# A change to a kernel

A Trainium2 kernel in raw Bass. Each change is traced through the code before it is run; then its result is given, and at the end why.

## The inputs

From the reference program:

~~~python
D_MODEL = 1024
BATCH = 1
SEQ = 256
DEPTH = 2
EPS = 1e-6
NEG_INF = -1e30
HEAD_DIM = 64
ATT_HEADS = 8
ATT_WIDTH = ATT_HEADS * HEAD_DIM
MOBA_BLOCK = 256
MOBA_TOPK = 3
MOBA_Q_CHUNK = 32
ROPE_THETA = 10000.0
CONV_WIDTH = 256
CONV_GROUPS = 4
CONV_KERNEL = 31
GLA_HEADS = 4
GLA_DK = 64
GLA_DV = 64
GLA_KWIDTH = GLA_HEADS * GLA_DK
GLA_VWIDTH = GLA_HEADS * GLA_DV
GLA_GATE_RANK = 16
GLA_TAU = 16.0
GLA_CHUNK = 64
MIX_WIDTH = ATT_WIDTH + CONV_WIDTH + GLA_VWIDTH
IN_WIDTH = 3 * ATT_WIDTH + 2 * CONV_WIDTH + 2 * GLA_KWIDTH + 2 * GLA_VWIDTH + GLA_GATE_RANK
D_FF = 2816
FFN_RES = 0.5
N_MOD = 9
DEPTH_2 = 4
N_MIXERS = 3
MEM_LEN = 256
DA_HEADS = 8
DA_QK_DIM = 64
DA_V_DIM = 2 * DA_QK_DIM
Q_BLOCK = 128
REL_BUCKETS = 32
REL_MAX_DIST = 128
HG_EXPAND = 128
HG_HEADS = D_MODEL // HG_EXPAND
HG_V_DIM = D_MODEL // HG_HEADS
HG_CHUNK = 64
SG_CHUNK = 128
SG_GROUPS = 8
SG_WIDTH = D_MODEL
SG_GROUP_DIM = SG_WIDTH // SG_GROUPS
CA_HEADS = 4
CA_HEAD_DIM = D_MODEL // CA_HEADS
def setup_inputs(seed=0):
    out = dict(first_inputs(seed))
    for name, value in second_inputs(seed + 1).items():
        if name != "x":
            out[name + "_2"] = value
    return out
def setup_inputs(seed=0):
    import zlib
    import numpy as np
    out = dict(_drawn_inputs(seed))
    spreads = {}
    factors = {'ffn1_norm': 2.807,
     'q_norm': 8.0,
     'k_norm': 8.0,
     'conv_b': 2.83,
     'conv_norm_g': 2.887,
     'conv_norm_b': 5.801,
     'gla_gate_b': 5.476,
     'gla_out_norm': 5.093,
     'ffn2_norm': 3.195,
     'norm_cross_2': 8.0,
     'norm_mem_2': 8.0,
     'norm_final_2': 2.819,
     'da_lk1_2': 3.573,
     'da_lk2_2': 6.297,
     'da_subln_2': 3.188,
     'hg_lower_bounds_2': 5.121,
     'hg_onorm_2': 6.033,
     'sg_vnorm_2': 8.0}
    for name, (base, spread) in spreads.items():
        noise = np.random.default_rng([zlib.crc32(name.encode()), seed]).standard_normal(out[name].shape)
        drawn = base * np.exp(spread * noise) if base else spread * noise
        out[name] = __import__('jax').numpy.asarray(drawn.astype(out[name].dtype))
    for name, factor in factors.items():
        out[name] = (out[name] * factor).astype(out[name].dtype)
    return out
~~~

## The kernel

This version passes the check below. Parts that the changes do not touch are left out, as marked.

~~~python
from contextlib import ExitStack
import numpy as np
import concourse.bass as bass
from concourse import mybir
F32 = mybir.dt.float32
F32R = mybir.dt.float32r
I32 = mybir.dt.int32
ALU = mybir.AluOpType
ACT = mybir.ActivationFunctionType
AX = mybir.AxisListType
P = 128
D = 1024
KT = D // P
S = 256
ST = S // P
DEPTH1 = 2
DEPTH2 = 4
DFF = 2816
STEPS = DFF // 256
# ... lines 20 to 22 left out
SLOTS = 4
UNIT = 2048
AHEAD = SLOTS - 1
# ... lines 26 to 34 left out
for _name, _n in (("ident", 128), ("ones", 128), ("block", 128), ("rope", 128), ("causal", 384),
# ... lines 36 to 40 left out
def shape_constants():
    c = np.zeros((P, N_CONST), np.float32)
    def put(name, a):
        at, n = CONST[name]
# ... lines 45 to 49 left out
    rope = np.zeros((P, P))
    for m in range(P):
        if m % HD < HD // 2:
            rope[m + HD // 2, m] = -1.0
        else:
            rope[m - HD // 2, m] = 1.0
    put("rope", rope)
# ... lines 57 to 83 left out
    at = 0
# ... lines 85 to 91 left out
_rows(1, (("norm_mix_2", 32), ("norm_cross_2", 32), ("norm_ffn_2", 32), ("da_subln_2", 2),
          ("hg_onorm_2", 1), ("q_norm", 2), ("k_norm", 2), ("gla_out_norm", 2)))
_rows(2, (("ada_b0", 72),))
_rows(3, (("ada_b1", 72),))
class Stage:
# ... lines 97 to 103 stand in the diff
        self.reads, self.modnorm, self.units, self.src = reads, modnorm, units, src
# ... lines 105 to 111 stand in the diff
        self.what, self.cols, self.token_major = what, cols, token_major
class Plan:
    def __init__(self):
        self.stream = []
        self.slot = 0
        self.uses = [0] * SLOTS
        self.reads = [0] * SLOTS
        self.stages = []
    def unit(self, src, size, what, cols=256, token_major=False, bank=True):
        s = self.slot
        u = Unit(len(self.stream), s, self.uses[s], self.reads[s], what, cols, token_major, bank)
# ... lines 123 to 125 left out
        self.slot = (s + 1) % SLOTS
        return u
    def columns(self, w, c0, n, what, token_major=False, cols=256, bank=True):
        view = w.rearrange("(k p) m -> p k m", p=P)
        return [self.unit(view[:, :, c0 + 256 * i:c0 + 256 * i + cols], KT * cols, (what, i), cols, token_major, bank)
                for i in range(n)]
    def ffn(self, w_in, w_out):
        self.slot = 0
        a_view = w_in.rearrange("(k p) m -> p k m", p=P)
        st = Stage(kind="ffn", uses=list(self.uses), reads=list(self.reads), pos=len(self.stream))
# ... lines 136 to 143 left out
        self.slot = 2
        self.slot = 0
        for j in range(1, STEPS):
            ab(j)
            out(j - 1)
        self.slot = 2
        out(STEPS - 1)
        self.slot = 0
        return st
def build(nc, a, out):
    ctx = ExitStack()
    with ctx:
# ... lines 156 to 160 left out
        whi = sb("whi", [P, SLOTS, UNIT], F32R)
        wlo = sb("wlo", [P, SLOTS, UNIT], F32R)
        x = sb("x", [P, KT, S])
        hhi = sb("hhi", [P, KT, S], F32R)
        hlo = sb("hlo", [P, KT, S], F32R)
        mhi = sb("mhi", [P, KT, S], F32R)
        mlo = sb("mlo", [P, KT, S], F32R)
# ... lines 168 to 171 left out
        mods = sb("mods", [P, 2 * N_MOD * KT])
        gain = sb("gain", [P, KT])
        scale_out = sb("scale_out", [P, KT])
        silu_c = sb("silu_c", [P, KT])
        taps = sb("taps", [P, DEPTH1, 2, CONV_K])
        rstd = sb("rstd", [P, 2, S])
        cs = sb("cs", [P, 2, S])
        gate_w = sb("gate_w", [P, DEPTH1, S])
        lower = sb("lower", [P, 2, KT])
# ... lines 181 to 183 left out
        ps = ctx.enter_context(nc.psum_tensor("ps", [P, 8, 512], F32))
# ... lines 185 to 190 left out
        def col(name, i=0, n=1):
            tile, at = ROWS[name]
            return vec[:, tile, at + i:at + i + n]
# ... lines 194 to 201 left out
        norm_x = work(0, KT, S)
        silu_a, product = work(2048, 2, S), work(2560, 2, S)
        tok = work(2048, ST, D)
        ada_acc, ada_raw = work(3584, 4, 256), work(4608, ADA_BUFS, KT, 256)
# ... lines 206 to 235 left out
        xk, xv, xq = work(2048, KT, S), work(4096, ST, D), work(6144, KT, S)
# ... lines 237 to 240 left out
        used = [sem(f"unit_used{i}") for i in range(SLOTS)]
        read = [sem(f"bank_read{i}") for i in range(SLOTS)]
        q = {n: sem(n) for n in (
# ... lines 244 to 246 left out
            "ffn_out norm_sq norm_ss norm_ln norm_rs norm_gain norm_t norm_hi norm_lo "
# ... lines 248 to 259 left out
        PRO = Lane("pro_v", "vec cols line pos ang sin_a sin_b sin_c sin_d sin_e sin_f sin cos_a cos_b cos_c "
# ... lines 261 to 264 left out
        plan = Plan()
        stages = plan.stages
        tally = dict.fromkeys("norm modnorm ffn gn heads masked pairs tree rope project out diff".split(), 0)
# ... lines 268 to 271 left out
        def norm(name, i, ready, bank, mod=None, source=None):
            st = Stage(kind="norm", i=take("norm"), gain=(name, KT * i), ready=ready, bank=bank, mod=mod,
                       source=source, free=last_use[0], pos=len(plan.stream), reads=list(plan.reads),
                       modnorm=take("modnorm", mod is not None))
            stages.append(st)
            return st
        def project(name, units, src="h", l=0):
            if src == "h":
                last_use[0] = units[-1]
            stages.append(Stage(kind="project", units=units, src=src, name=name, l=l, free=()))
            return units
        def out_project(w, mod=None):
            units = plan.columns(w, 0, 4, "out")
            last_use[0] = units[-1]
            stages.append(Stage(kind="out", mixer=stages[-1], units=units, mod=mod, i=take("out")))
            return [(read[u.slot], u.read + 1) for u in units]
        def ffn(w_in, w_out, mod=None, ada=None):
            st = plan.ffn(w_in, w_out)
            st.i, st.mod, st.ada = take("ffn"), mod, ada
            last_use[0] = Unit(0, 1, plan.uses[1] - 1, 0, None)
            stages.append(st)
            return [(q["x_new"], 4 * st.i + p + 1) for p in range(4)]
        stages.append(Stage(kind="prologue"))
        norm("norm_mem_2", 0, [(q["tok_copied"], p + 1) for p in range(4)], 4, source="mem")
        stages.append(Stage(kind="start"))
        ready = [(q["tok_copied"], p + 5) for p in range(4)]
        for l in range(DEPTH1):
            norm("ffn1_norm", l, ready, 2, mod=(l, 0))
            ready = ffn(a["ffn1_w_in"][l], a["ffn1_w_out"][l], mod=(l, 0), ada=((8, (4, 4) + 8 * (2,)), (52, 10 * (2,)))[l])
            norm("mix_norm", l, ready, 2, mod=(l, 1))
            w = a["mix_w_in"][l]
            units = plan.columns(w, 2816, 1, "c_r") + plan.columns(w, 2960, 1, "c_g", cols=P)
            units += plan.columns(w, 2304, 1, "c_k") + plan.columns(w, 2048, 1, "c_q")
            units += plan.columns(w, 1536, 1, "conv_a") + plan.columns(w, 1792, 1, "conv_g")
            units += plan.columns(w, 0, 2, "mq", bank=False) + plan.columns(w, 512, 2, "mk", bank=False)
            units += plan.columns(w, 2560, 1, "c_v", token_major=True)
            units += plan.columns(w, 1024, 2, "mv", token_major=True)
            last_use[0] = units[-1]
            stages.append(Stage(kind="mix1", l=l, units=units, last=units[-1], gn=take("gn", 5), heads=take("heads", 8),
                                masked=take("masked", 8), pairs=take("pairs", 4), tree=take("tree"),
                                rope=take("rope", 4)))
            ready = out_project(a["mix_w_out"][l], mod=(l, 1))
            norm("ffn2_norm", l, ready, 4, mod=(l, 2))
            ready = ffn(a["ffn2_w_in"][l], a["ffn2_w_out"][l], mod=(l, 2), ada=(32, 10 * (2,)) if l == 0 else None)
        for i in range(DEPTH2):
            norm("norm_mix_2", i, ready, 2)
            j = i // 3
            if i % 3 == 0:
                w = a["da_w_in_2"][j]
                units = project("diff", plan.columns(w, 0, 4, "dq") + plan.columns(w, D, 4, "dk")
                                + plan.columns(w, 2 * D, 4, "dv", token_major=True))
                stages.append(Stage(kind="diff", j=j, layer=i, units=units, last=units[-1], n=take("diff"),
# ... lines 324 to 326 left out
            elif i % 3 == 1:
                w = a["hg_w_in_2"][j]
                units = project("hgrn", plan.columns(w, 0, 4, "hq") + plan.columns(w, D, 4, "hf")
                                + plan.columns(w, 2 * D, 4, "hv", token_major=True))
                tree = take("tree")
                stages.append(Stage(kind="tree8", units=units, tree=tree))
                gate = project("hgate", plan.columns(w, 3 * D, 4, "hgate"))
                stages[-1].free = [(q["level_cp"], LEVELS * tree + 8)]
                stages.append(Stage(kind="hgrn_out", units=gate, last=gate[-1], tree=tree, gn=take("gn", 4)))
                w_out = a["hg_w_out_2"][j]
            else:
                w = a["sg_w_in_2"][j]
                units = project("sgu", plan.columns(w, 0, 4, "su") + plan.columns(w, D, 4, "sv", token_major=True))
                stages.append(Stage(kind="sgu", units=units, last=units[-1]))
# ... lines 341 to 348 stand in the diff
                                pairs=take("pairs", 4)))
            ready = out_project(a["ca_w_o_2"][i])
            norm("norm_ffn_2", i, ready, 4)
            ready = ffn(a["ffn_w_gu_2"][i], a["ffn_w_down_2"][i])
        norm("norm_final_2", 0, ready, 2, source="final")
        stages.append(Stage(kind="final"))
        current = None
        for st in stages:
            if st.kind == "norm" and st.source is None:
                current = st.i
            st.h = current
        n_norms = sum(st.kind == "norm" for st in stages)
        n_stream = len(plan.stream)
# ... lines 362 to 369 left out
        def product_of(u):
            return used[u.slot], u.use + 1
        def split_ahead(split):
            at = [0]
            last = {}
            def ahead(pos, far=AHEAD):
                while at[0] < n_stream and at[0] <= pos + far:
                    s, use, _, size = plan.stream[at[0]]
                    if last.get(s, -1) >= max(pos, 0):
                        return
                    split(s, use, size)
                    last[s] = at[0]
                    at[0] += 1
            return ahead
        def tiles4(v, cols, keep=slice(None)):
            return v.rearrange("p (c t) -> p c t", t=cols)[:, keep, :]
        def ffn_pos(st, j):
            base = st.pos + 2 + 4 * (j - 1)
            return (st.pos, st.pos + 1, None, None) if j == 0 else (base, base + 1, base + 2, base + 3)
# ... lines 389 to 411 left out
        def _(sp):
# ... lines 413 to 415 left out
            def stream(upto):
                while sent[0] < min(upto, n_stream):
                    s, use, src, size = plan.stream[sent[0]]
# ... lines 419 to 429 left out
                    else:
                        load(landed[s], dst.rearrange("p (k m) -> p k m", k=KT), src)
# ... lines 432 to 443 left out
            for st in stages:
                if st.kind == "prologue":
# ... lines 446 to 462 left out
                    for n, name in enumerate(("da_lq1_2", "da_lk1_2", "da_lq2_2", "da_lk2_2")):
# ... lines 464 to 477 left out
                elif st.kind == "ffn":
                    stream(st.pos + 2)
                    if st.ada:
                        u, per = st.ada
                        stream(st.pos + 2 + 4)
                        if st.i:
                            sp.wait_ge(q["norm_lo"], 8 * (st.h + 1))
                        for j in range(STEPS - 1):
                            stream(st.pos + 2 + 4 * min(j + 1, STEPS - 1))
# ... lines 487 to 489 left out
                    stream(st.pos + 2 + 4 * (STEPS - 1) + 2)
                elif st.kind in ("project", "mix1", "out"):
                    if st.kind == "project" and st.name == "diff":
                        d = next(t for t in stages if t.kind == "diff" and t.units is st.units)
                        sp.wait_ge(q["ffn_lo"], STEPS * (3 + d.layer) + 1)
# ... lines 495 to 498 left out
                    if st.kind == "project" and st.name == "sgu":
                        sp.wait_ge(q["ffn_lo"], STEPS * 5 + 1)
                        load(q["aux_in"], s_w, a["sg_w_s_2"][0].rearrange("g t s -> t g s"))
                        load(q["aux_in"], s_bias, a["sg_b_s_2"][0].partition_broadcast(P))
                    stream(st.units[-1].pos + 1)
                elif st.kind == "final":
# ... lines 505 to 510 left out
        def _(pool):
            nc.gpsimd.memset(gate_w[96:128, :, :], 0.0).then_inc(q["pro_s"], 1)
            for s, use, _, size in plan.stream:
# ... lines 514 to 516 left out
                if use > 0:
                    pool.wait_ge(used[s], use)
# ... lines 519 to 521 left out
        def _(act):
            f = nc.scalar.activation
            def round_hi(s, use, size):
                act.wait_ge(landed[s], 16 * (use + 1))
                if use > 0:
                    act.wait_ge(used[s], use)
                f(whi[:, s, 0:size], raw[:, s, 0:size], ACT.Copy).then_inc(hi_done[s], 1)
            ahead = split_ahead(round_hi)
            def prologue(st):
                for p in range(4):
                    act.wait_ge(q["tok_turned"], p + 1)
                    f(x[:, 2 * p:2 * p + 2, :], ps[:, 4 + p, :], ACT.Copy).then_inc(q["tok_copied"], 1)
                act.wait_ge(*PRO.at(0, "vec"))
                f(silu_c[:, :], col("c", 0, KT), ACT.Silu).then_inc(q["c_ready"], 1)
# ... lines 536 to 543 left out
            def start(st):
                for p in range(4):
                    act.wait_ge(q["tok_turned"], 4 + p + 1)
                    act.wait_ge(q["norm_t"], 8)
                    act.wait_ge(q["norm_sq"], 4)
                    f(x[:, 2 * p:2 * p + 2, :], ps[:, 4 + p, :], ACT.Copy).then_inc(q["tok_copied"], 1)
                ahead(-1)
            def log_exp_tables():
                nc.scalar.preload_act_table_set("natural_log_exp_and_others")
# ... lines 553 to 559 stand in the diff
                for p in range(4):
                    act.wait_ge(*st.ready[p])
                    f(norm_x[:, 2 * p:2 * p + 2, :], x[:, 2 * p:2 * p + 2, :], ACT.Square).then_inc(q["norm_sq"], 1)
                act.wait_ge(q["norm_ss"], i + 1)
                f(rstd[:, 0, :], ps[:, st.bank, 0:S], ACT.Ln, bias=eps, scale=1.0 / D).then_inc(q["norm_ln"], 1)
                act.wait_ge(q["norm_ln"], i + 1)
                f(rstd[:, 1, :], rstd[:, 0, :], ACT.Exp, scale=-0.5).then_inc(q["norm_rs"], 1)
                if st.source == "final":
                    return
                if st.free and st.source is None:
                    act.wait_ge(used[st.free.slot], st.free.use + 1)
                hi = mhi if st.source == "mem" else hhi
                for k in range(KT):
                    act.wait_ge(q["norm_t"], 8 * i + k + 1)
                    if st.mod is None:
                        f(hi[:, k, :], norm_x[:, k, :], ACT.Copy).then_inc(q["norm_hi"], 1)
                    else:
# ... lines 577 to 582 stand in the diff
                    ahead(pa)
                    act.wait_ge(used[0], st.uses[0] + j + 1)
                    if st.reads[1] + j > 0:
                        act.wait_ge(read[1], st.reads[1] + j)
                    f(silu_a, ps[:, 0, :], ACT.Silu).then_inc(read[0], 1)
                    ahead(pb)
                    if j:
                        ahead(o1)
                    act.wait_ge(read[1], st.reads[1] + j + 1)
# ... lines 592 to 598 stand in the diff
                "conv_g": (ACT.Sigmoid, 1.0, lambda i: conv_sig),
                "dq": (ACT.Copy, 0.125, lambda i: dq[:, 2 * i:2 * i + 2, :]),
                "dk": (ACT.Copy, 1.0, lambda i: dk[:, 2 * i:2 * i + 2, :]),
                "hq": (ACT.Silu, 1.0, lambda i: hq[:, 2 * i:2 * i + 2, :]),
                "hgate": (ACT.Silu, 1.0, lambda i: h_gate[:, 2 * i:2 * i + 2, :]),
# ... lines 604 to 609 stand in the diff
                ahead(u.pos)
                name, i = u.what
                if name not in COPIES and name != "hf":
                    return
                act.wait_ge(*product_of(u))
# ... lines 615 to 621 left out
            def project(st):
                for u in st.units:
                    take_out(u)
# ... lines 625 to 633 left out
            def exp_rows(J, src, dst, bias, total):
                for n, (a_, b_) in enumerate(zip(src, dst)):
                    m = f(b_, a_, ACT.Exp, bias=bias[:, n:n + 1], accum_out=total[:, n:n + 1])
                m.then_inc(q["exped"], 1)
            def mix1(st):
                us = st.units
                GA = 4 * st.l
                for n, u in enumerate(us):
                    take_out(u)
                    if n == 5:
                        log_exp_tables()
                        act.wait_ge(q["gate_v"], 2 * st.l + 1)
                        for t in range(2):
                            m = f(gate_abs[:, t, :], ps[:, 7, 256 * t:256 * t + 256], ACT.Abs,
                                  bias=col("gla_gate_b", 2 * st.l + t))
                        m.then_inc(q["gate_s"], 1)
                        for k, (func, scale, bias) in enumerate(((ACT.Exp, -1.0, None), (ACT.Ln, 1.0, const("one")))):
                            act.wait_ge(q["gate_s"], GA + k + 1)
                            kw = {} if bias is None else {"bias": bias}
# ... lines 653 to 661 left out
                    if 7 <= n <= 10:
                        ahead(us[n + 1].pos)
# ... lines 664 to 673 left out
                for t in range(2):
                    m = f(conv_y[:, t, :], conv_y[:, t, :], ACT.Silu, bias=col("conv_norm_b", 2 * st.l + t))
# ... lines 676 to 678 left out
                act.wait_ge(used[st.last.slot], st.last.use + 1)
                f(hhi[:, 4:6, :], conv_y, ACT.Copy).then_inc(q["conv_hi"], 1)
                for j in range(8 + 3):
# ... lines 682 to 687 left out
                    if 1 <= j <= 8:
# ... lines 689 to 692 left out
                        f(m_pt[:, (j - 1) % 2, :], ps[:, 6, 0:384], ACT.Copy).then_inc(q["turned"], 1)
                    if j >= 4 and j % 2 == 0:
                        pair = (j - 4) // 2
                        act.wait_ge(q["values_mm"], st.heads + j - 2)
                        f(hhi[:, pair, :], ps[:, (7, 3)[pair % 2], 0:S], ACT.Copy).then_inc(q["values_hi"], 1)
# ... lines 698 to 701 left out
                f(hhi[:, 6:8, :], m_t[:, 0, :], ACT.Copy).then_inc(q["tree_hi"], 1)
            def diff(st):
                for j in range(8 + 5):
# ... lines 705 to 717 left out
                    if 1 <= j <= 8:
# ... lines 719 to 721 left out
                        f(d_pt[:, (j - 1) % 2, :], ps[:, 6, 0:384], ACT.Copy).then_inc(q["turned"], 1)
                    if j >= 5 and j % 2:
                        root(g, 2, 2 * HD, d_rs)
                    if j >= 6 and j % 2 == 0:
                        act.wait_ge(q["gn_out"], g + 1)
                        if pair == 0:
                            act.wait_ge(used[st.last.slot], st.last.use + 1)
                        f(hhi[:, 2 * pair:2 * pair + 2, :], d_sq, ACT.Copy).then_inc(q["values_hi"], 1)
            def hgrn_out(st):
                log_exp_tables()
                for pair in range(4):
# ... lines 733 to 739 left out
                    if pair == 0:
                        act.wait_ge(used[st.last.slot], st.last.use + 1)
                    f(hhi[:, 2 * pair:2 * pair + 2, :], h_sq, ACT.Copy).then_inc(q["tree_hi"], 1)
            def sgu(st):
# ... lines 744 to 753 left out
                for p in range(4):
                    act.wait_ge(q["sgu_v"], SG_V + 2 * p + 2)
                    if p == 0:
                        act.wait_ge(used[st.last.slot], st.last.use + 1)
                    f(hhi[:, 2 * p:2 * p + 2, :], s_t[:, p % 2, :], ACT.Copy).then_inc(q["sgu_hi"], 1)
            def cross(st):
                for j in range(4 + 3):
# ... lines 761 to 768 left out
                    if 1 <= j <= 4:
# ... lines 770 to 772 left out
                        f(x_pt[:, (j - 1) % 2, :], ps[:, 6, :], ACT.Copy).then_inc(q["turned"], 1)
                    if j >= 3:
                        h = j - 3
                        act.wait_ge(q["values_mm"], st.heads + h + 1)
                        if h == 0:
                            act.wait_ge(used[st.last.slot], st.last.use + 1)
                        f(hhi[:, 2 * h:2 * h + 2, :], ps[:, (7, 3)[h % 2], :], ACT.Copy).then_inc(q["values_hi"], 1)
# ... lines 780 to 782 left out
            def final(st):
# ... lines 784 to 794 left out
        def _(dve):
            v = nc.vector
            stt, tt, ts = v.scalar_tensor_tensor, v.tensor_tensor, v.tensor_scalar
            def take_lo(s, use, size):
# ... lines 799 to 801 left out
                if use > 0:
                    dve.wait_ge(used[s], use)
                tt(wlo[:, s, 0:size], raw[:, s, 0:size], whi[:, s, 0:size].bitcast(F32),
                   ALU.subtract).then_inc(lo_done[s], 1)
            ahead = split_ahead(take_lo)
# ... lines 807 to 809 left out
            def prologue(st):
                dve.wait_ge(q["rows_turned"], 1)
                for t, n in enumerate((128, 105, 72, 72)):
# ... lines 813 to 818 left out
                pro("cols", v.tensor_copy(bias_cols[0:BUCKETS, :], ps[0:BUCKETS, 1, 128:136]))
                dve.wait_ge(q["misc_turned"], 2)
                pro("line", v.tensor_copy(bias_line[0:8, :], ps[0:8, 0, 0:384]))
                pro("pos", v.tensor_copy(angle, pos_i))
# ... lines 823 to 828 left out
                for name, dst, shift in (("sin", turned_sin, 0.0), ("cos", turned_cos, 0.25)):
# ... lines 830 to 832 left out
                    pro(name + "_d", stt(dst, turns, -t1, angle, ALU.mult, ALU.add))
                    pro(name + "_e", stt(dst, turns, -t2, dst, ALU.mult, ALU.add))
                    pro(name + "_f", stt(dst, turns, -t3, dst, ALU.mult, ALU.add))
# ... lines 836 to 847 left out
                for j in range(2):
                    ts(lam[:, 12 + j:13 + j], col("da_subln_2", j), 1.0 - LAM_INIT[j], None, ALU.mult)
                pro("cols_s", ts(lam[:, 14:16], col("q_norm", 0, 2), 0.125, None, ALU.mult))
                bounds = col("hg_lower_bounds_2", 0, 32).rearrange("p (n k) -> p n k", n=4)
# ... lines 852 to 854 left out
                pro("mx_d", tt(lb[:, 4:8, :], bounds, lb[:, 0:1, :].broadcast_to([P, 4, KT]), ALU.subtract))
# ... lines 856 to 866 left out
            def ada_pair(u, s=0):
# ... lines 868 to 872 left out
                for k in range(KT):
                    for c in range(2):
# ... lines 875 to 877 left out
                        else:
                            dve.wait_ge(q["ada_sum"], 8 * u + 2 * k + c - 1)
                            m = stt(acc, w, silu_c[:, k:k + 1], acc, ALU.mult, ALU.add)
# ... lines 881 to 889 left out
            def start(st):
                dve.wait_ge(q["c_ready"], 1)
                dve.wait_ge(q["tok_turned"], 8)
                for u in range(0, 8, 2):
                    ada_pair(u, u // 2 % 2)
                ada_columns(0, 8, 1)
# ... lines 896 to 902 stand in the diff
                    l, n = st.mod
                    sc = 72 * l + 8 * (3 * n + 1)
                    dve.wait_ge(q["norm_t"], 8 * i)
                    stt(gain[:, :], mods[:, sc:sc + 8], 1.0, col(name, at, KT), ALU.add, ALU.mult)\
# ... lines 907 to 919 stand in the diff
                        shift = mods[:, c:c + 1]
# ... lines 921 to 926 stand in the diff
                    pa, pb, o0, o1 = ffn_pos(st, j)
                    ahead(pb)
                    dve.wait_ge(read[0], st.reads[0] + j + 1)
                    dve.wait_ge(used[1], st.uses[1] + j + 1)
                    if lo0 + j > 0:
                        dve.wait_ge(q["ffn_lo"], lo0 + j)
                    tt(product, silu_a, rows2(ps[:, 1, :]), ALU.mult).then_inc(read[1], 1)
                    ahead(o1 if j else pb + 1)
                    dve.wait_ge(q["ffn_hi"], lo0 + j + 1)
                    tt(glo[:, :, :], product, ghi[:, :, :].bitcast(F32), ALU.subtract).then_inc(q["ffn_lo"], 1)
                    if st.ada and j < STEPS - 1:
# ... lines 938 to 944 stand in the diff
                if st.mod:
                    l, n = st.mod
                    c = 72 * l + 8 * (3 * n + 2)
                    if 4 * st.i > 0:
                        dve.wait_ge(q["x_new"], 4 * st.i)
                    ts(scale_out[:, :], mods[:, c:c + 8], 0.5, None, ALU.mult).then_inc(q["ffn_scale"], 1)
                    dve.wait_ge(q["ffn_scale"], st.i + 1)
                for p in range(4):
                    if p < 3:
                        dve.wait_ge(q["ffn_out"], 3 * st.i + p + 1)
                    else:
                        dve.wait_ge(used[3], st.uses[3] + STEPS)
                    if st.mod:
                        for t in range(2):
                            k = 2 * p + t
                            m = stt(x[:, k, :], ps[:, 4 + p, 256 * t:256 * t + 256], scale_out[:, k:k + 1], x[:, k, :],
                                    ALU.mult, ALU.add)
# ... lines 962 to 968 stand in the diff
                    dve.wait_ge(*product_of(u))
                    if st.mod:
                        l, k3 = st.mod
                        for t in range(2):
                            k = 2 * n + t
                            c = 72 * l + 8 * (3 * k3 + 2) + k
                            m = stt(x[:, k, :], ps[:, u.slot, 256 * t:256 * t + 256], mods[:, c:c + 1], x[:, k, :],
# ... lines 976 to 984 left out
            def take_out(u):
                ahead(u.pos)
# ... lines 987 to 996 left out
            def project(st):
                for u in st.units:
                    take_out(u)
            def scaled(g, src, gain_col, dst, rs):
                dve.wait_ge(q["gn_rs"], g + 1)
                stt(dst, src, gain_col, rs, ALU.mult, ALU.mult).then_inc(q["gn_out"], 1)
# ... lines 1003 to 1006 left out
            def up(st, L, Q, K, F):
# ... lines 1008 to 1012 left out
                elif L > 1:
# ... lines 1014 to 1017 left out
                    first = fv[:, :, 0, 0:1].broadcast_to([P, n, m])
                    second = fv[:, :, 1, 0:1].broadcast_to([P, n, m])
                    tt(qv[:, :, 1, :], qv[:, :, 1, :], first, ALU.mult).then_inc(q["level_up"], 1)
# ... lines 1021 to 1025 left out
            def keep_level(st, L, A, heads, source):
# ... lines 1027 to 1029 left out
                for h in range(heads):
                    src = source(h, L)
# ... lines 1032 to 1043 left out
            def mix1(st):
# ... lines 1045 to 1047 left out
                def taps_on(n):
                    for _ in range(n):
# ... lines 1050 to 1054 left out
                        if j == 0:
                            m = ts(conv_acc[:, t, :], h, w, col("conv_b", 2 * l + t), ALU.mult, ALU.add)
                        else:
                            dve.wait_ge(q["taps_v"], base + tap[0] - 1)
                            m = stt(conv_acc[:, t, :], h, w, conv_acc[:, t, :], ALU.mult, ALU.add)
                        m.then_inc(q["taps_v"], 1)
                        tap[0] += 1
                def rope(b):
# ... lines 1063 to 1065 left out
                    dve.wait_ge(q["rope_mm"], st.rope + b + 1)
                    if st.rope + b > 0:
                        dve.wait_ge(q["rope_done"], st.rope + b)
# ... lines 1069 to 1073 left out
                for n, u in enumerate(us):
# ... lines 1075 to 1092 left out
                    if 8 <= n <= 11:
                        b = n - 8
                        if st.rope + b > 1:
                            dve.wait_ge(q["rope_done"], st.rope + b - 1)
# ... lines 1097 to 1105 left out
                stt(conv_acc, rows2(ps[:, 5, :]), -1.0 / HD, conv_acc, ALU.mult, ALU.add).then_inc(q["conv_v"], 1)
# ... lines 1107 to 1114 left out
                tt(hlo[:, 4:6, :], conv_y, hhi[:, 4:6, :].bitcast(F32), ALU.subtract).then_inc(q["conv_lo"], 1)
# ... lines 1116 to 1118 left out
                def source(h, L):
# ... lines 1120 to 1159 left out
            def diff(st):
                dve.wait_ge(q["aux_in"], (16, 64)[st.n])
                for j in range(8 + 5):
# ... lines 1163 to 1189 left out
                    if j >= 6 and j % 2 == 0:
# ... lines 1191 to 1195 left out
                        tt(hlo[:, 2 * pair:2 * pair + 2, :], rows2(d_sq),
                           hhi[:, 2 * pair:2 * pair + 2, :].bitcast(F32), ALU.subtract).then_inc(q["values_lo"], 1)
            def tree8(st):
                dve.wait_ge(q["mix_f"], MIX_F[0] + 16 + 4)
                def source(h, L):
                    return ps[:, 4 - 4 * (L % 2) + h // 2, 256 * (h % 2):256 * (h % 2) + 256]
                for L in range(LEVELS):
                    up(st, L, hq, hk, hf)
                    if L:
                        keep_level(st, L - 1, h_A, 8, source)
                keep_level(st, LEVELS - 1, h_A, 8, source)
            def hgrn_out(st):
                for pair in range(4):
                    g, n = st.gn + pair, tree_base(st.tree) + pair
                    scaled(g, ps[:, 4 + pair % 2, :], col("hg_onorm_2"), h_sq, h_rs)
# ... lines 1211 to 1216 left out
                    tt(hlo[:, 2 * pair:2 * pair + 2, :], rows2(h_sq), hhi[:, 2 * pair:2 * pair + 2, :].bitcast(F32),
                       ALU.subtract).then_inc(q["tree_lo"], 1)
            def sgu(st):
# ... lines 1220 to 1229 left out
                for p in range(4):
# ... lines 1231 to 1236 left out
                    for n in range(2):
                        g = 2 * p + n
                        bias = s_bias[:, g:g + 1, :].broadcast_to([P, ST, P])
                        m = stt(t[:, n, :].rearrange("p (a b) -> p a b", a=ST),
                                ps[:, 6 + p % 2, 256 * n:256 * n + 256].rearrange("p (a b) -> p a b", a=ST),
                                col("sg_vnorm_2", g), bias, ALU.mult, ALU.add)
# ... lines 1243 to 1247 left out
                    tt(hlo[:, 2 * p:2 * p + 2, :], t, hhi[:, 2 * p:2 * p + 2, :].bitcast(F32), ALU.subtract)\
                        .then_inc(q["sgu_lo"], 1)
            def cross(st):
                for j in range(4 + 3):
# ... lines 1252 to 1266 left out
                    if j >= 3:
                        h = j - 3
                        dve.wait_ge(q["values_hi"], st.pairs + h + 1)
                        tt(hlo[:, 2 * h:2 * h + 2, :], rows2(ps[:, (7, 3)[h % 2], :]),
                           hhi[:, 2 * h:2 * h + 2, :].bitcast(F32), ALU.subtract).then_inc(q["values_lo"], 1)
            run = dict(prologue=prologue, start=start, norm=norm, ffn=ffn, project=project, mix1=mix1, diff=diff,
                       tree8=tree8, hgrn_out=hgrn_out, sgu=sgu, cross=cross, out=outp, final=lambda st: None)
            for st in stages:
                run[st.kind](st)
        @block_.tensor
        def _(pe):
            mm = nc.tensor.matmul
# ... lines 1279 to 1284 left out
            def product(dst, w, xh, xl, first, last):
                wh, wl = w
                mm(dst, wh, xh, start=first, stop=False)
                mm(dst, wh, xl, start=False, stop=False)
                return mm(dst, wl, xh, start=False, stop=last)
            def tiles(slot, cols=256):
# ... lines 1291 to 1296 stand in the diff
                    pe.wait_ge(read[u.slot], u.read)
                for e in extra:
                    pe.wait_ge(*e)
                if src == "mem":
# ... lines 1301 to 1306 stand in the diff
                            pe.wait_ge(q["norm_lo"], 8 * h + k + 1)
                        c = slice(P * m, P * m + P)
                        dst = ps[:, u.slot, 256 * m:256 * m + 256]
                        if u.token_major:
                            first, last = k == 0, k == KT - 1
                            mm(dst, xh[:, k, c], th[:, k, :], start=first, stop=False)
                            mm(dst, xh[:, k, c], tl[:, k, :], start=False, stop=False)
                            o = mm(dst, xl[:, k, c], th[:, k, :], start=False, stop=last)
                        else:
                            o = product(dst, (th[:, k, c], tl[:, k, c]), xh[:, k, :], xl[:, k, :], k == 0, k == KT - 1)
                o.then_inc(used[u.slot], 1)
            def ada_pair(u, s=0):
                pe.wait_ge(q["ada_sum"], 8 * (u + 2))
                for c in range(2):
                    for t in range(2):
                        at = 2 * (u + c) + t
                        dst = ps[:, 3, at:at + 1] if isinstance(u, int) else ps[:, 3, bass.ds(at, 1)]
                        o = mm(dst, ada_acc[:, 2 * s + c, P * t:P * t + P], ones[:, 0:1], start=True, stop=True)
# ... lines 1325 to 1336 left out
            def prologue(st):
# ... lines 1338 to 1342 left out
                for t, n in enumerate((128, 105, 72, 72)):
# ... lines 1344 to 1349 left out
                pe.wait_ge(*PRO.at(0, "cols"))
                mm(ps[0:8, 0, 0:384], bias_cols[0:BUCKETS + 1, :], bucket[0:BUCKETS + 1, :], start=True,
                   stop=True).then_inc(q["misc_turned"], 1)
            def start(st):
                pe.wait_ge(q["token_in"], 16)
# ... lines 1355 to 1361 stand in the diff
                for p in range(4):
                    pe.wait_ge(q["norm_sq"], 4 * st.i + p + 1)
                    for k in (2 * p, 2 * p + 1):
                        o = mm(ps[:, st.bank, 0:S], ones, norm_x[:, k, :], start=k == 0, stop=k == KT - 1)
                o.then_inc(q["norm_ss"], 1)
            def ffn(st):
                U, R = st.uses, st.reads
                lo0 = STEPS * st.i
                def weights_of(slot, n):
                    pe.wait_ge(hi_done[slot], U[slot] + n + 1)
                    pe.wait_ge(lo_done[slot], U[slot] + n + 1)
                def ab(slot, n, first=False):
                    weights_of(slot, n)
# ... lines 1375 to 1384 stand in the diff
                    o.then_inc(used[slot], 1)
                def outs(n, first=False):
                    pe.wait_ge(q["ffn_lo"], n + (lo0 + 1))
                    for t in range(2):
                        weights_of(2 + t, n)
                        for m in range(KT):
                            w = (whi[:, 2 + t, P * m:P * m + P], wlo[:, 2 + t, P * m:P * m + P])
                            dst = ps[:, 4 + m // 2, 256 * (m % 2):256 * (m % 2) + 256]
                            for i, (a_, b_) in enumerate(((w[0], ghi), (w[0], glo), (w[1], ghi))):
                                o = mm(dst, a_, b_[:, t, :], start=first and t == 0 and i == 0 and m % 2 == 0,
                                       stop=False, skip_group_check=True)
                        o.then_inc(used[2 + t], 1)
                ab(0, 0, first=True)
                ab(1, 0)
                def step(n, first=False):
                    ab(0, n + 1)
                    ab(1, n + 1)
                    outs(n, first)
# ... lines 1403 to 1407 left out
                with pe.Fori(2, STEPS - 1) as n:
# ... lines 1409 to 1411 left out
                pe.wait_ge(q["ffn_lo"], lo0 + STEPS)
                for t in range(2):
                    weights_of(2 + t, STEPS - 1)
                for m in range(KT):
                    dst = ps[:, 4 + m // 2, 256 * (m % 2):256 * (m % 2) + 256]
                    for t in range(2):
                        w = (whi[:, 2 + t, P * m:P * m + P], wlo[:, 2 + t, P * m:P * m + P])
                        for i, (a_, b_) in enumerate(((w[0], ghi), (w[0], glo), (w[1], ghi))):
                            o = mm(dst, a_, b_[:, t, :], start=False, stop=t == 1 and i == 2 and m % 2 == 1,
                                   skip_group_check=True)
                        if m == KT - 1:
                            o.then_inc(used[2 + t], 1)
                    if m in (1, 3, 5):
                        o.then_inc(q["ffn_out"], 1)
# ... lines 1426 to 1431 stand in the diff
            def level(st, L, Q, K, heads, dst, part):
                base = UPS * st.tree
                if L:
                    pe.wait_ge(q["level_up"], base + (1 if L == 1 else 3 * L - 3))
                for h in range(heads):
                    rows_, tile = part(h)
                    d = dst(h, L)
                    if L == LEVELS - 1:
                        o = mm(d[:, 0:P], K[rows_, tile, 0:P], Q[rows_, tile, P:S], start=True, stop=True)
                        continue
                    for t in range(ST):
                        c = slice(P * t, P * t + P)
                        o = mm(d[:, c], K[rows_, tile, c], Q[rows_, tile, c], start=True, stop=True)
                o.then_inc(q["level_mm"], 1)
            def over_tokens(dst, V, cols, A):
                mm(dst[:, 0:S], V[:, 0, cols], A[:, 0:S], start=True, stop=False)
                return mm(dst[:, P:S], V[:, 1, cols], A[:, S:S + P], start=False, stop=True)
            def mix1(st):
                us, l = st.units, st.l
                for n, u in enumerate(us):
                    extra = [(q["gn_out"], st.gn + n - 9)] if n >= 10 else []
                    unit(u, "h", st.h, extra)
                    if n == 2:
                        pe.wait_ge(*bank_read(us[1]))
                        for t in range(2):
                            o = mm(ps[:, 7, 256 * t:256 * t + 256], gate_w[96:128, l, P * t:P * t + P],
# ... lines 1458 to 1464 left out
                    if 9 <= n <= 12:
                        rope(st, n - 9)
                pe.wait_ge(q["taps_v"], 2 * CONV_K * (l + 1))
                mm(ps[:, 5, :], block, conv_acc, start=True, stop=True).then_inc(q["conv_mm"], 1)
                pe.wait_ge(q["conv_v"], 2 * l + 1)
                pe.wait_ge(q["conv_s"], 4 * l + 1)
                mm(ps[:, 5, :], block, conv_sq, start=True, stop=True).then_inc(q["conv_mm"], 1)
                for w_, c in all_read(us):
                    pe.wait_ge(w_, c)
                pe.wait_ge(q["rope_done"], st.rope + 4)
# ... lines 1475 to 1478 left out
                for j in range(8 + 3):
                    if j < 8:
# ... lines 1481 to 1484 left out
                        mm(d[:, 0:P], mq[rows_, tile, 0:P], mk[rows_, tile, 0:P], start=True, stop=True)
                        mm(d[:, P:384], mq[rows_, tile, P:S], mk[rows_, tile, :], start=True, stop=True)\
# ... lines 1487 to 1511 left out
            def rope(st, b):
                pe.wait_ge(q["gn_out"], st.gn + b + 1)
                if st.rope + b > 1:
                    pe.wait_ge(q["rope_done"], st.rope + b - 1)
                pe.wait_ge(q["gate_v"], 2 * st.l + 1)
                pe.wait_ge(q["gate_s"], 4 * st.l + 1)
                mm(ps[:, 6 + b % 2, :], const("rope"), m_t[:, b % 2, :], start=True, stop=True)\
# ... lines 1519 to 1588 left out
            def cross(st):
# ... lines 1590 to 1616 left out
            def final(st):
                pe.wait_ge(q["norm_t"], 8 * n_norms)
# ... lines 1619 to 1642 left out
~~~

## The check

Each version is built for the chip and then run in the instruction-level simulator with its race detector on. The run must end, and the outputs must be finite and agree with the reference within bounds. A version can fail by a data race, a semaphore race, a deadlock, NaN or inf, wrong values, a read of memory that it has not written, or a refusal by the build. The simulator fills memory that was never written with NaN and refuses most reads of bytes that still belong to an earlier tile.

## Change 1, to the kernel above

~~~diff
--- before.py
+++ after.py
@@ -97,7 +97,7 @@
     def __init__(self, kind, i=None, gain=None, ready=None, bank=None, mod=None, source=None, free=None,
                  pos=None, reads=None, modnorm=None, units=None, src=None, name=None, l=None, mixer=None,
                  uses=None, ada=None, last=None, gn=None, heads=None, masked=None, pairs=None, tree=None,
-                 rope=None, j=None, layer=None, n=None, h=None):
+                 rope=None, j=None, layer=None, n=None, h=None, early=False, late=None):
         self.kind = kind
         self.i, self.gain, self.ready, self.bank = i, gain, ready, bank
         self.mod, self.source, self.free, self.pos = mod, source, free, pos
@@ -105,7 +105,7 @@
         self.name, self.l, self.mixer, self.uses = name, l, mixer, uses
         self.ada, self.last, self.gn, self.heads = ada, last, gn, heads
         self.masked, self.pairs, self.tree, self.rope = masked, pairs, tree, rope
-        self.j, self.layer, self.n, self.h = j, layer, n, h
+        self.j, self.layer, self.n, self.h, self.early, self.late = j, layer, n, h, early, late
 class Unit:
     def __init__(self, pos, slot, use, read, what, cols=256, token_major=False, bank=True):
         self.pos, self.slot, self.use, self.read, self.bank = pos, slot, use, read, bank
@@ -341,8 +341,11 @@
                 w_out = a["sg_w_out_2"][j]
             ready = out_project(w_out)
             wkv = a["ca_w_kv_2"][i]
-            kunits = project("cross", plan.columns(wkv, 0, 4, "xk"), src="mem")
-            norm("norm_cross_2", i, ready, 4)
+            kunits = project("cross", plan.columns(wkv, 0, 2, "xk"), src="mem")
+            st = norm("norm_cross_2", i, ready, 4)
+            st.early = True
+            kunits = kunits + project("cross", plan.columns(wkv, 512, 2, "xk2"), src="mem")
+            stages[-1].late = st
             vunits = project("cross", plan.columns(wkv, D, 4, "xv", token_major=True), src="mem")
             qunits = project("cross", plan.columns(a["ca_w_q_2"][i], 0, 4, "xq"))
             stages.append(Stage(kind="cross", units=kunits + vunits + qunits, last=qunits[-1], heads=take("heads", 4),
@@ -553,7 +556,7 @@
             def norm(st):
                 i = st.i
                 log_exp_tables()
-                if i:
+                if st.early:
                     ahead(st.pos)
                 if 8 * i > 0:
                     act.wait_ge(q["norm_lo"], 8 * i)
@@ -577,6 +580,8 @@
                         l, n = st.mod
                         at = 72 * l + 8 * (3 * n) + k
                         f(hi[:, k, :], norm_x[:, k, :], ACT.Identity, bias=mods[:, at:at + 1]).then_inc(q["norm_hi"], 1)
+                if i:
+                    ahead(st.pos)
             def ffn(st):
                 for j in range(STEPS):
                     pa, pb, o0, o1 = ffn_pos(st, j)
@@ -592,7 +597,7 @@
                     if st.uses[3] + j > 0:
                         act.wait_ge(used[3], st.uses[3] + j)
                     f(ghi[:, :, :], product, ACT.Copy).then_inc(q["ffn_hi"], 1)
-                ahead(ffn_pos(st, STEPS)[3] - 2)
+                ahead(ffn_pos(st, STEPS)[3] - 2, 2)
             COPIES = {
                 "c_r": (ACT.Silu, 1.0, lambda i: c_r), "c_g": (ACT.Copy, 1.0, lambda i: c_g),
                 "c_k": (ACT.Copy, 1.0, lambda i: c_k), "c_q": (ACT.Copy, 0.125, lambda i: c_q),
@@ -604,6 +609,7 @@
                 "su": (ACT.Gelu, 1.0, lambda i: su[:, 2 * i:2 * i + 2, :]),
                 "sv": (ACT.Gelu, 1.0, lambda i: sv[:, :, 256 * i:256 * i + 256]),
                 "xk": (ACT.Copy, 1.0, lambda i: xk[:, 2 * i:2 * i + 2, :]),
+                "xk2": (ACT.Copy, 1.0, lambda i: xk[:, 2 * i + 4:2 * i + 6, :]),
                 "xq": (ACT.Copy, 0.0625, lambda i: xq[:, 2 * i:2 * i + 2, :]),
             }
             def take_out(u):
@@ -896,7 +902,7 @@
                 ahead(-1)
             def norm(st):
                 i = st.i
-                if i:
+                if st.early:
                     ahead(st.pos)
                 name, at = st.gain
                 if st.mod is not None:
@@ -907,13 +913,8 @@
                         .then_inc(q["norm_gain"], 1)
                     dve.wait_ge(q["norm_gain"], st.modnorm + 1)
                 dve.wait_ge(q["norm_rs"], i + 1)
-                for k in range(KT):
-                    g = gain[:, k:k + 1] if st.mod is not None else col(name, at + k)
-                    stt(norm_x[:, k, :], x[:, k, :], g, rstd[:, 1, :], ALU.mult, ALU.mult).then_inc(q["norm_t"], 1)
-                if st.source == "final":
-                    return
                 hi, lo = (mhi, mlo) if st.source == "mem" else (hhi, hlo)
-                for k in range(KT):
+                def low(k):
                     shift = 0.0
                     if st.mod is not None:
                         c = 72 * l + 24 * n + k
@@ -921,6 +922,16 @@
                     dve.wait_ge(q["norm_hi"], 8 * i + k + 1)
                     stt(lo[:, k, :], norm_x[:, k, :], shift, hi[:, k, :].bitcast(F32), ALU.add, ALU.subtract)\
                         .then_inc(q["norm_lo"], 1)
+                for k in range(KT):
+                    g = gain[:, k:k + 1] if st.mod is not None else col(name, at + k)
+                    stt(norm_x[:, k, :], x[:, k, :], g, rstd[:, 1, :], ALU.mult, ALU.mult).then_inc(q["norm_t"], 1)
+                    if k and st.source != "final":
+                        low(k - 1)
+                if st.source == "final":
+                    return
+                low(KT - 1)
+                if i:
+                    ahead(st.pos)
             def ffn(st):
                 lo0 = STEPS * st.i
                 for j in range(STEPS):
@@ -938,7 +949,7 @@
                         u0, per = st.ada
                         for n in range(per[j] // 2):
                             ada_pair(u0 + sum(per[:j]) + 2 * n, n)
-                ahead(ffn_pos(st, STEPS)[3] - 2, 0)
+                ahead(ffn_pos(st, STEPS)[3] - 2, 2)
                 if st.ada:
                     u0, per = st.ada
                     ada_columns(u0, u0 + sum(per), st.i + 2)
@@ -962,7 +973,6 @@
                     else:
                         m = tt(x[:, 2 * p:2 * p + 2, :], x[:, 2 * p:2 * p + 2, :], rows2(ps[:, 4 + p, :]), ALU.add)
                     m.then_inc(q["x_new"], 1)
-                ahead(ffn_pos(st, STEPS)[3] - 2)
             def outp(st):
                 for n, u in enumerate(st.units):
                     ahead(u.pos)
@@ -1291,6 +1301,15 @@
                 return [t[:, slot, 0:KT * cols].rearrange("p (k m) -> p k m", k=KT) for t in (whi, wlo)]
             def h_parts(src):
                 return (mhi, mlo) if src == "mem" else (hhi, hlo)
+            def both(slot, th, tl, h):
+                for k in range(KT):
+                    pe.wait_ge(q["norm_lo"], 8 * h + k + 1)
+                    for i, (w, x_) in enumerate(((th, hhi), (th, hlo), (tl, hhi))):
+                        for m in range(2):
+                            o = mm(ps[:, slot, 256 * m:256 * m + 256], w[:, k, P * m:P * m + P], x_[:, k, :],
+                                   start=k == 0 and i == 0 and m == 0, stop=k == KT - 1 and i == 2 and m == 1,
+                                   skip_group_check=True)
+                return o
             def unit(u, src, h, extra=()):
                 weights(u)
                 if u.read > 0:
@@ -1301,6 +1320,9 @@
                     pe.wait_ge(q["norm_lo"], 8)
                 xh, xl = h_parts(src)
                 th, tl = tiles(u.slot, u.cols)
+                if src == "h" and not u.token_major and u.cols == 2 * P:
+                    both(u.slot, th, tl, h).then_inc(used[u.slot], 1)
+                    return
                 for m in range(u.cols // P if not u.token_major else ST):
                     for k in range(KT):
                         if src == "h" and h is not None and m == 0:
@@ -1355,7 +1377,9 @@
                 turn_tokens(1)
                 for u in range(0, 8, 2):
                     ada_pair(u, u // 2 % 2)
-            def norm(st):
+            def norm(st, late=False):
+                if st.early and not late:
+                    return
                 if st.bank < SLOTS:
                     if st.reads[st.bank] > 0:
                         pe.wait_ge(read[st.bank], st.reads[st.bank])
@@ -1375,10 +1399,11 @@
                     if not (isinstance(n, int) and R[slot] + n == 0):
                         pe.wait_ge(read[slot], R[slot] + n)
                     th, tl = tiles(slot)
+                    if first:
+                        both(slot, th, tl, st.h).then_inc(used[slot], 1)
+                        return
                     for m in range(2):
                         for k in range(KT):
-                            if first and m == 0:
-                                pe.wait_ge(q["norm_lo"], 8 * st.h + k + 1)
                             c = slice(P * m, P * m + P)
                             o = product(ps[:, slot, 256 * m:256 * m + 256], (th[:, k, c], tl[:, k, c]), hhi[:, k, :],
                                         hlo[:, k, :], k == 0, k == KT - 1)
@@ -1426,6 +1451,8 @@
             def project(st):
                 for n, u in enumerate(st.units):
                     unit(u, st.src, st.h, st.free if n == 0 else ())
+                    if n == 0 and st.late:
+                        norm(st.late, True)
             def group_sum(g, bank, src, what):
                 pe.wait_ge(q["gn_sq"], g + 1)
                 mm(ps[:, bank, :], what, src, start=True, stop=True).then_inc(q["gn_ss"], 1)
~~~

### Trace

1. Hunks in order.
- `Stage`: fields `early`, `late`.
- Builder: the four `xk` units become two `xk`, the norm `norm_cross_2` marked early (bank 4), then two `xk2` units carrying `late`.
- ACT `norm`: the opening `ahead(st.pos)` only when early; a new one at the end.
- ACT `ffn`: closing `ahead` gets distance 2.
- `COPIES`: `xk2` writes `xk[:, 4:8]`.
- DVE `norm`: same move of `ahead`; `low(k)` (hlo/mlo, `norm_lo`) is interleaved with the `norm_t` writes.
- DVE `ffn`: distance 0 becomes 2, before the x update; the `ahead` after the x update is removed.
- PE `both`: the two 256-column halves of a bank accumulate together, k outermost; used by `unit` and by the first `ab`.
- PE `norm` skips early ones; `project` runs the late one after its first unit.

2. Indices. `columns(wkv, 512, 2)` covers columns 512 to 1023 and the first pair 0 to 511. For `xk2`, i=0 writes tiles 4:6 and i=1 writes 6:8. With `xk` this fills all eight, and both lists reach the cross stage through `kunits + vunits + qunits`. `xk = work(2048, KT, S)` starts where `norm_x = work(0, KT, S)` ends, since KT*S = 2048. Writing the second half of xk after the norm therefore does not touch `norm_x`. `last_use` moves only for src "h", so the norm's `free` is still the last out unit, the last reader of hhi.

3. Can the late norm lock? In part 2 slots start at 0: out takes 0..3, xk takes 0,1, xk2 takes 2,3, xv starts at 0. Let p = `st.pos` = the first xk2 unit. ACT, entering the norm, runs `ahead(p)`: p (slot 2), p+1 (3), p+2 (0), p+3 (1). The repeat test `last.get(s, -1) >= max(pos, 0)` meets p-4..p-1, all below p. The splits wait on `used` from out units 2 and 3 and xk units 0 and 1, all issued by PE before xk2. DVE does the same ahead.

PE then has both halves of xk2 unit 0's weights. It waits `read[2]` for DVE's read of out unit 2, which DVE did in the earlier stage `out`. Then `norm(st.late, True)` waits `norm_sq`, which ACT raises after `st.ready`. ACT's wait on `norm_ss` is met without ACT having copied xk2, because the norm comes between xk2 unit 0 and unit 1. Unit 1 is in another bank, 3, and for that bank waits only for out's read. No cycle.

4. Are the late norm's operands ordered? The ones-matmul reads `norm_x` after `norm_sq`; DVE overwrites `norm_x` only after `norm_rs`, which follows `norm_ss`. Bank 4 is not used by units (banks 0..3), and the next cross work there lies behind xq, which waits on `norm_lo`. The `ready` values on `read[2]` and `read[3]` are reached by out's reads alone; the xk2 copies add later, on ACT after the norm. No early count can satisfy them.

5. DVE interleaving. k=0: write norm_x[0], `norm_t` = 8i+1. k=1: `norm_t` = 8i+2, then `low(0)` waits `norm_hi` >= 8i+1, which ACT gives after `norm_t` >= 8i+1. Middle, k=4: `low(3)` waits 8i+4 with `norm_t` already 8i+5. Last: `low(7)` after the loop waits 8i+8. `norm_lo` still rises in k order, so PE's wait 8h+k+1 names tile k. The closure's `l, n` are set under the same `st.mod` test. The final norm writes all eight `norm_t` and returns without `low`. ACT's `st.free` wait still precedes hhi, and DVE reaches hlo only through `norm_hi`. Closed.

6. Moved `ahead`. In an ffn with base b, `ffn_pos(st, 11)[3] - 2` = b+45-2 = b+43, the last of 44 units. Distance 2 admits b+44 and b+45, in slots 0 and 1, whose last ffn users are a and b of step 10. Those products are finished, because ACT and DVE have consumed them.

Does DVE now wait, before x is updated, on something needing x? It needs the printed `used` and the left-out lines at 799, presumably ACT's rounding. ACT rounds at the end of its own ffn, before the norm, needing only `landed` and `used`. SP's printed gates before the next units are `ffn_lo` counts: diff layer 0 needs 34, in ffn 3; layer 3 needs 67, in ffn 6; sgu needs 56, in ffn 5. Each is the first step of the ffn just run. SP's remaining left-out lines cannot be tested. No printed wait returns to `x_new`.

7. Does an ordinary norm starve? Its PE work needs no new weights, so splitting at the end is enough. After mix1 (13 units from slot 0) out uses slots 1,2,3,0 and ffn a0 takes 0. At the end `ahead(pos)` finds last[0] = pos-1 < pos and splits a0, then b0; a1 in slot 0 sees last[0] = pos and returns. PE's first `ab` pair has its weights. After an ffn, where mix1 or project units come next, four units in four slots pass. `start` handles the first ffn by `ahead(-1)`. The final norm has no units left to split.

8. `both` and written bits. At k=0, i=0, m=0 `start` is true, columns 0..255. The Trainium skill's PSUM page says that this clears the bits of the whole 2 KiB bank in the written quadrants, here all four. The m=1 matmul without start then overwrites columns 256..511; i=1,2 and k=1..7 accumulate in both halves. At k=7, i=2, m=1 `stop` is set. No second start clears a half-done sum. The halves use disjoint columns, as that page requires. The old terms th*hhi, th*hlo, tl*hhi are kept. `outs` carries the same one-start-per-bank form with `skip_group_check`.

Completion: `used` sits on the last matmul, and the TensorE page has matmuls complete in program order. The second half's sum is thus complete as well.

9. Which callers enter `both`? Project and mix1 units with src "h" pass `st.h`, an integer since `current` is set by the first norm with no source. Token-major units and `c_g` with 128 columns keep the old path. mem units are excluded by `src`.

What of out units? Their PE lines are left out. The old test `h is not None` allows for a call with no h. Were it made with src "h", `8 * h` would fail at build; with another src name the old path holds. The printed lines do not decide it, so it remains a reservation, not a finding.

10. First `ab`: `both(slot, th, tl, st.h)` for slots 0 and 1, n=0. For slot 0 it waits `norm_lo` tile by tile, as before; slot 1 is called without `first` and follows in the queue. The returned matmul increments `used[slot]` once and the early return skips the second increment. Counts are unchanged.

11. Weighing. The riskiest access is the ones-matmul moved behind xk2 unit 0; the early `ahead(st.pos)` on ACT and DVE, before either waits on the norm, closes it. Bank clearing closes by the single start. What remains is the left-out out call's `src`. The forecast is a pass.

Verdict before the run: it passes the check (chance of passing: 77 in 100).

### Result

The version passed the check. It also gave the right result on a Trainium2 chip.

## Why change 1 passed

A near version failed with a data race:

~~~text
RaceCondition: Single-core race (core 0)
READ(whi) without proper synchronization with prior op WRITE(whi) which is Activation instruction #633, but this READ is only synchronized with Activation instructions through #627.
Prior Instruction I-3412 : ACT Activation wait:S[unit_used2]>=57 out=[dt.float32r@whi_set+4096:[[8192, 128], [1, 2048]]] in=[dt.float32@raw_set+4096:[[8192, 128], [1, 2048]], 0, 1, 0] func=ActivationFunctionType.Copy  update:S[unit_hi2]++1
[cut]
~~~

From that version to this one:

~~~diff
--- before.py
+++ after.py
@@ -345,5 +345,5 @@
             st = norm("norm_cross_2", i, ready, 4)
             st.early = True
-            kunits += project("cross", plan.columns(wkv, 512, 2, "xk2"), src="mem")
+            kunits = kunits + project("cross", plan.columns(wkv, 512, 2, "xk2"), src="mem")
             stages[-1].late = st
             vunits = project("cross", plan.columns(wkv, D, 4, "xv", token_major=True), src="mem")
~~~

The easy break is in the builder. `project` stores the list it is given, `stages.append(Stage(kind="project", units=units, ...))`, and returns that same list. `kunits = kunits + project(...)` builds a new list, so the first cross stage keeps its two `xk` units and the second its two `xk2` units.

The near version's `+=` extends the stored list in place. PE's `for n, u in enumerate(st.units)` then runs both `xk2` units in the first stage and again in the second.

The message fits by count. Before the first cross projection, slot 2 has had 11 + 3 + 1 + 11 = 26 uses per layer, 52 for two, then 3 for diff and 1 for out: 56. So `xk2` unit 0 is use 56. Its first run raises `used[2]` to 57, which meets the write's `S[unit_used2]>=57`; that write fills slot 2 (offset 4096 = 2 * 2048) with the third `xv` unit. If the left-out `weights` waits as the printed `weights_of` does, the repeated product waits only for the old `hi_done` count, 57, already met. The reader is likely PE's second run of that unit; the message names only the write. The deciding rule, that in-place `+=` changes the stored list, is Python's, applied to the printed code. The near version on a chip is not run.

The trace in hindsight. Step 2 followed `kunits + vunits + qunits` to the cross stage but never asked whether joining the lists alters the stored stage, so the deciding line went unexamined.

Step 3 is false in "runs `ahead(p)`: p (slot 2), p+1 (3), p+2 (0), p+3 (1)": the last `xk` unit's `ahead(p-1)` already reaches p+2, so only p+3 is new. Step 11 inherits this: "the early `ahead(st.pos)` ... closes it" is false, since unit p was split already.

Step 10 is false in "for slots 0 and 1": only `ab(0, 0, first=True)` takes `both`.

Steps 6 and 9 left hidden lines open; the pass settles that SP's stream does not lock and that the out call builds.

To carry over. When a builder stores a list in a stage and returns the same list, check whether a change that joins lists makes a new one or extends the stored one, which repeats units and lets a slot be refilled before its second read.
